# A change to a kernel

A Trainium2 kernel in raw Bass. Each change is traced through the code before it is run; then its result is given, and at the end why.

## The inputs

From the reference program:

~~~python
D_MODEL = 1024
BATCH = 1
SEQ = 512
DEPTH = 2
HEAD_DIM = 64
GROUP_HEADS = 4
GROUP_WIDTH = GROUP_HEADS * HEAD_DIM
N_GROUPS = 4
MIX_WIDTH = N_GROUPS * GROUP_WIDTH
BLOCK = 128
NEG_INF = -1e30
FOX_H = GROUP_HEADS
FOX_BIAS_INIT = 3.0
MLA_H = GROUP_HEADS
MLA_Q_RANK = D_MODEL // 4
MLA_KV_RANK = D_MODEL // 8
MLA_NOPE = HEAD_DIM
MLA_ROPE = HEAD_DIM // 2
MLA_V = HEAD_DIM
ROPE_THETA = 10000.0
SB_H = GROUP_HEADS
SWA_H = GROUP_HEADS
SWA_KV_H = 2
WINDOW = 128
D_FF = ((8 * D_MODEL + 767) // 768) * 256
ALPHA = (2.0 * DEPTH) ** 0.25
BETA = (8.0 * DEPTH) ** -0.25
SPLIT_SIZES = (
    FOX_H * HEAD_DIM, FOX_H * HEAD_DIM, FOX_H * HEAD_DIM, FOX_H,
    MLA_Q_RANK, MLA_KV_RANK, MLA_ROPE,
    SB_H * HEAD_DIM, SB_H * HEAD_DIM, SB_H * HEAD_DIM,
    SWA_H * HEAD_DIM, SWA_KV_H * HEAD_DIM, SWA_KV_H * HEAD_DIM,
)
IN_WIDTH = sum(SPLIT_SIZES)
ATT_HEADS = 8
ATT_KV_HEADS = 2
IDX_HEADS = 8
IDX_DIM = 64
TOPK_MAX = 256
Q_BLOCK = 128
RWKV_HEADS = 4
RWKV_HEAD = 64
def setup_inputs(seed=0):
    out = dict(first_inputs(seed))
    for name, value in second_inputs(seed + 1).items():
        if name != "x":
            out[name + "_2"] = value
    return out
def setup_inputs(seed=0):
    import zlib
    import numpy as np
    out = dict(_drawn_inputs(seed))
    spreads = {}
    factors = {'mla_g_q': 5.295,
     'mla_g_kv': 3.622,
     'swa_sinks': 3.17,
     'mix_g': 2.682,
     'att_q_norm_2': 8.0,
     'att_k_norm_2': 8.0,
     'rwkv_a0_2': 3.95,
     'rwkv_gn_w_2': 6.208,
     'rwkv_gn_b_2': 6.321,
     'rwkv_v0_2': 200.0,
     'rwkv_v_down_2': 64.0,
     'rwkv_v_up_2': 64.0,
     'gdn_o_norm_2': 5.386}
    for name, (base, spread) in spreads.items():
        noise = np.random.default_rng([zlib.crc32(name.encode()), seed]).standard_normal(out[name].shape)
        drawn = base * np.exp(spread * noise) if base else spread * noise
        out[name] = __import__('jax').numpy.asarray(drawn.astype(out[name].dtype))
    for name, factor in factors.items():
        out[name] = (out[name] * factor).astype(out[name].dtype)
    return out
~~~

## The kernel

This version passes the check below. Parts that the changes do not touch are left out, as marked.

~~~python
from contextlib import ExitStack
import numpy as np
import concourse.bass as bass
from concourse import mybir
F32 = mybir.dt.float32
FR = mybir.dt.float32r
ALU = mybir.AluOpType
ACT = mybir.ActivationFunctionType
AX_X = mybir.AxisListType.X
P = 128
T = 512
NT = 4
D = 1024
DFF = 2816
NF = DFF // P
ALPHA = 4.0 ** 0.25
NEG = -1e30
SENT = -3e38
WCH = 1024
NRAW = 3
NHL = 3
AHEAD = NHL - 1
C_ID, C_U, C_ONE, C_CM = 0, 128, 256, 384
C_LT, C_PM, C_SM = 512, 640, 768
C_EXTRA = 896
C_AB = C_EXTRA
C_SWA = C_AB + 2
# ... lines 28 to 30 left out
C_BI = C_RP2 + 256
C_BS = C_BI + 128
C_BR = C_BS + 128
C_IND = C_BR + 128
C_LV = C_IND + 2
N2 = C_LV + 12 * 128
def make_consts():
# ... lines 38 to 51 left out
    def rope_tab(half):
        pos = np.arange(T, dtype=f)
        inv = (f(10000.0) ** (-np.arange(half, dtype=f) / f(half))).astype(f)
        ang = (pos[:, None] * inv[None, :]).astype(f)
        cs = np.stack([np.cos(ang), np.sin(ang)], 0).astype(f)
        return cs.reshape(2, NT, P, half).transpose(2, 0, 1, 3).reshape(P, -1)
    c1 = np.concatenate(common + [ab] + swa + [rope_tab(16)], 1)
    same = (r // 64) == (c // 64)
    lv = []
    for k in range(6):
        w = 1 << k
        m = ((r // (2 * w)) == (c // (2 * w))) & ((r // w) % 2 == 0) & ((c // w) % 2 == 1)
        lv.append(m.astype(f))
    for k in range(6):
        lv.append(lv[k].T.copy())
    ind = np.stack([(i < 64), (i >= 64)], 1).astype(f)
    c2 = np.concatenate(common + [rope_tab(32), (same & (r <= c)).astype(f), (same & (r < c)).astype(f),
                                  (same & (r > c)).astype(f), ind] + lv, 1)
    assert c1.shape[1] == N1 and c2.shape[1] == N2
    return np.ascontiguousarray(c1.astype(f)), np.ascontiguousarray(c2.astype(f))
def flat(x):
    if x is None:
        return []
    if isinstance(x, tuple) and len(x) == 2 and isinstance(x[1], int) and isinstance(x[0], str):
        return [x]
    out = []
    for y in x:
        out += flat(y)
    return out
class Queue:
    def __init__(self, name, chain):
        self.name, self.chain = name, chain
        self.ops, self.n, self.pend = [], 0, []
    def after(self, *toks):
        self.pend += flat(toks)
    def __call__(self, fn, *toks, inc=True):
        w = flat(toks) + self.pend
        self.pend = []
        if self.chain and self.n:
            w.append((self.name, self.n))
        if inc:
            self.n += 1
        self.ops.append((fn, w, (self.name, 1) if inc else None))
        return (self.name, self.n)
    def dma(self, sem, count, fn, *toks):
        self.ops.append((fn, flat(toks) + self.pend, (sem, 16)))
        self.pend = []
        count[sem] = count.get(sem, 0) + 16
        return (sem, count[sem])
    def mark(self):
        return (self.name, self.n)
class Slots:
    def __init__(self, bufs):
        self.bufs, self.free, self.held, self.at = bufs, [[] for _ in bufs], [False] * len(bufs), 0
    def take(self):
        i = self.at % len(self.bufs)
        self.at += 1
        assert not self.held[i], "slot held"
        self.held[i] = True
        return i, self.bufs[i], self.free[i]
    def release(self, i, *toks):
        self.held[i] = False
        self.free[i] = flat(toks)
def weight_order(A):
    out = []
    def one(name, l, r0, nk, c0, n):
        M = A[name]
        M = M[l // 2, l % 2] if len(M.shape) == 4 else M[l]
        out.append(((name, l, r0, nk, c0, n), M))
    def f(name, l, c0, n):
        for s in range(n // P):
            one(name, l, 0, 8, c0 + s * P, P)
    def t(name, l, r0, K, c0, n):
        kk = max(1, WCH // n)
        for k0 in range(0, K, kk):
            one(name, l, r0 + k0 * P, min(kk, K - k0), c0, n)
    def ffn(g, u, d, l):
        for grp in range(2):
            for i in range(11):
                f(g, l, (11 * grp + i) * P, P)
                f(u, l, (11 * grp + i) * P, P)
            for half in range(2):
                t(d, l, 11 * grp * P, 11, half * 512, 512)
# ... lines 135 to 159 left out
def build_program(nc, A, out, dbg):
    ctx = ExitStack()
    with ctx:
        sems = {}
        def sem(name):
            if name not in sems:
                sems[name] = ctx.enter_context(nc.semaphore(name))
            return sems[name]
        def sb(name, n, dt=F32):
            return ctx.enter_context(nc.sbuf_tensor(name, [P, n], dt))
        def sb2(*pair):
            with nc.sbuf_tensor(pair[0][0], [P, pair[0][1]], pair[0][2]) as a:
                pass
            b = ctx.enter_context(nc.sbuf_tensor(pair[1][0], [P, pair[1][1]], pair[1][2]))
            assert pair[1][1] >= pair[0][1]
            return a, b
        dcount = {}
        PE, V, S, G, SP = (Queue(n, c) for n, c in
                           (("pe", False), ("dve", True), ("act", True), ("pool", True), ("sp", False)))
        ENG = (PE, V, S, G)
# ... lines 180 to 191 left out
        AR = 13700
        h_T, arena = sb2(("h_T", 11 * 2 * T, FR), ("arena", AR, F32))
        psum = [ctx.enter_context(nc.psum_tensor(f"ps{i}", [P, 512], F32)) for i in range(8)]
        RAW = Slots(wraw)
        HL = Slots(whl)
        PR = Slots(prm)
        B = Slots(psum)
        R = Slots(scr)
        sm_at = [0]
        xtm = x_tm[:, :].rearrange("p (t d) -> p t d", t=NT)
        xTs = x_T[:, :].rearrange("p (c k t) -> p c k t", c=2, k=8)
        xTh, xTl = xTs[:, 0], xTs[:, 1]
        hTs = h_T[:, :].rearrange("p (c f t) -> p c f t", c=2, f=11)
        hTh, hTl = hTs[:, 0], hTs[:, 1]
        mx = mix[:, :].rearrange("p (t d) -> p t d", t=NT)
        ident = con[:, C_ID:C_ID + P]
        uu = con[:, C_U:C_U + P]
        ones = con[:, C_ONE:C_ONE + P]
        cmask = con[:, C_CM:C_CM + P]
        ltm = con[:, C_LT:C_LT + P]
        pmask = con[:, C_PM:C_PM + P]
        smask = con[:, C_SM:C_SM + P]
        def sml():
            sm_at[0] += 1
            o = (sm_at[0] % 64) * 16
            return small[:, o:o + 16]
        def marks():
            return [q.mark() for q in ENG if q.n]
        def barrier():
            m = marks()
            for q in ENG:
                q.after(m)
            return m
        ar_at = [0]
        def take(n, view=None, **kw):
            o = ar_at[0]
            ar_at[0] += n
            assert ar_at[0] <= AR, ar_at[0]
            v = arena[:, o:o + n]
            return v.rearrange(view, **kw) if view else v
        def rget(n, src, view=None):
            i, buf, free = PR.take()
            dst = buf[:, 0:n]
            if view:
                dst = dst.rearrange("p (k n) -> p k n", k=view)
            return i, dst, SP.dma(f"p{i}", dcount, lambda e: e.dma_start(dst, src), free)
        weights = weight_order(A)
        staged = []
        def stage(M, r0, nk, c0, n):
            src = M[r0:r0 + nk * P, c0:c0 + n].rearrange("(k p) n -> p k n", p=P)
            ri, raw, rfree = RAW.take()
            raw = raw[:, 0:nk * n].rearrange("p (k n) -> p k n", k=nk)
            tr = SP.dma(f"w{ri}", dcount, lambda e: e.dma_start(raw, src), rfree)
            i, (wh, wl), free = HL.take()
            wh = wh[:, 0:nk * n].rearrange("p (k n) -> p k n", k=nk)
            wl = wl[:, 0:nk * n].rearrange("p (k n) -> p k n", k=nk)
            t = S(lambda e: e.activation(wh, raw, ACT.Copy), tr, free)
            t = G(lambda e: e.tensor_tensor(wl, raw, wh.bitcast(F32), ALU.subtract), t)
            RAW.release(ri, t)
            staged.append((i, (wh, wl), t))
        wat = [0]
        def wmat(name, l, r0, nk, c0, n):
            assert weights[wat[0]][0] == (name, l, r0, nk, c0, n), (weights[wat[0]][0], (name, l, r0, nk, c0, n))
            wat[0] += 1
            while len(staged) < min(wat[0] + AHEAD, len(weights)):
                nm, M = weights[len(staged)]
                stage(M, *nm[2:])
            return staged[wat[0] - 1]
        def mms(lst, *toks):
            t = None
            for n, (o, l, r, st, sp) in enumerate(lst):
                t = PE(lambda e, o=o, l=l, r=r, st=st, sp=sp: e.matmul(o, l, r, start=st, stop=sp,
                                                                      skip_group_check=True),
                       *(toks if n == 0 else ()), inc=(n == len(lst) - 1))
            return t
        def trs(lst, *toks):
            t = None
            for n, (o, x) in enumerate(lst):
                k = x.shape[0]
                b = x.base_partition() if callable(x.base_partition) else x.base_partition
                t = PE(lambda e, o=o, x=x, k=k: e.transpose(o, x, ident[0:k, 0:k]),
                       *(toks if n == 0 else ()), inc=(n == len(lst) - 1))
            return t
        alt = [0]
        def copy(dst, src, *toks, scale=None, eng=None):
            if eng is None:
                alt[0] += 1
                eng = "S" if alt[0] % 2 else "V"
            if eng == "S":
                if scale is None:
                    return S(lambda e: e.activation(dst, src, ACT.Copy), *toks)
                return S(lambda e: e.activation(dst, src, ACT.Copy, scale=scale), *toks)
            if scale is None:
                return V(lambda e: e.tensor_copy(dst, src), *toks)
            return V(lambda e: e.tensor_scalar(dst, src, scale, None, ALU.mult), *toks)
        def tt(dst, a, b, op, *toks):
            return V(lambda e: e.tensor_tensor(dst, a, b, op), *toks)
        def ts(dst, a, s1, s2, o1, o2, *toks):
            if s2 is None:
                return V(lambda e: e.tensor_scalar(dst, a, s1, None, o1), *toks)
            return V(lambda e: e.tensor_scalar(dst, a, s1, s2, o1, o2), *toks)
        def stt(dst, a, s, b, o1, o2, *toks):
            return V(lambda e: e.scalar_tensor_tensor(out=dst, in0=a, scalar=s, in1=b, op0=o1, op1=o2), *toks)
        def act(dst, src, f, *toks, **kw):
            return S(lambda e: e.activation(dst, src, f, **kw), *toks)
        def red(dst, src, op, *toks, **kw):
            return V(lambda e: e.tensor_reduce(dst, src, AX_X, op, **kw), *toks)
        def rec(dst, src, *toks):
            return V(lambda e: e.reciprocal(dst, src), *toks)
        def vcopy(dst, src, *toks):
            return V(lambda e: e.tensor_copy(dst, src), *toks)
        def memset(dst, v, *toks):
            return V(lambda e: e.memset(dst, v), *toks)
        def rstd(dst, ssq, scale, eps, *toks):
            t = ts(dst, ssq, scale, eps, ALU.mult, ALU.add, *toks)
            t = act(dst, dst, ACT.Sqrt, t)
            return rec(dst, dst, t)
        def bc(ap, shape):
            return ap.broadcast_to(shape)
        def dma_small(batch, dst, src, *toks):
            return S.dma(batch, dcount, lambda e: e.dma_start(dst, src, allow_slow_non_contiguous=True), *toks)
        colat = {}
        coln = [0]
        tcol = None
        def load_cols(name, src, k):
            nonlocal tcol
            o = coln[0]
            coln[0] += k
            assert coln[0] <= 256
            colat[name] = cols[:, o:o + k]
            tcol = dma_small("cols", cols[:, o:o + k], src.rearrange("(k p) -> p k", p=P))
        tcon = S.dma("con", dcount, lambda e: e.dma_start(con[:, 0:N1], A["c_one"]))
        tx = None
        for i in range(NT):
            tx = SP.dma("xin", dcount, lambda e, i=i: e.dma_start(xtm[:, i, :], A["x"][0, i * P:(i + 1) * P, :]))
        for l in range(2):
            load_cols(("gq", l), A["mla_g_q"][l], 2)
            load_cols(("gkv", l), A["mla_g_kv"][l], 1)
            load_cols(("mixg", l), A["mix_g"][l], 8)
            load_cols(("mixn", l), A["mix_norm_2"][l], 8)
            for j in range(2):
# ... lines 333 to 337 left out
        def load_row(batch, src, n, *toks):
            o = pb_at[0]
            pb_at[0] += n
            dst = pbuf[:, o:o + n]
            t = dma_small(batch, dst, src.unsqueeze(0).broadcast_to([P, n]), *toks)
            return dst, t
        def split(h, lo, src, *toks, scale=None):
            t = copy(h, src, *toks, scale=scale, eng="S")
            if scale is None:
                return tt(lo, src, h.bitcast(F32), ALU.subtract, t)
            return stt(lo, src, scale, h.bitcast(F32), ALU.mult, ALU.subtract, t)
        def to_T(src, scale_col, *toks):
            last = []
            for k in range(8):
                i, b, fr = B.take()
                t = trs([(b[:, j * P:(j + 1) * P], src[:, j, k * P:(k + 1) * P]) for j in range(NT)], fr, *toks)
                sc = None if scale_col is None else scale_col[:, k:k + 1]
                t = split(xTh[:, k, :], xTl[:, k, :], b[:, :], t, scale=sc)
                B.release(i, t)
                last.append(t)
            return last
        def proj_F(M, c0, rd):
            wi, (wh, wl), tw = wmat(*M, 0, 8, c0, P)
            i, b, fr = B.take()
            lst = []
            for k in range(8):
                lst += [(b[:, :], wh[:, k, :], xTh[:, k, :], k == 0, False),
                        (b[:, :], wh[:, k, :], xTl[:, k, :], False, False),
                        (b[:, :], wl[:, k, :], xTh[:, k, :], False, k == 7)]
            t = mms(lst, fr, tw, rd)
            HL.release(wi, t)
            return i, b, t
        def proj_T(M, r0, K, c0, n, lh, ll, rd, finish):
            bks = [B.take() for _ in range(NT)]
            kk = max(1, WCH // n)
            for k0 in range(0, K, kk):
                nk = min(kk, K - k0)
                wi, (wh, wl), tw = wmat(*M, r0 + k0 * P, nk, c0, n)
                lst = []
                for q in range(nk):
                    k = k0 + q
                    for j in range(NT):
                        o = bks[j][1][:, 0:n]
                        xh, xl = lh[:, k, j * P:(j + 1) * P], ll[:, k, j * P:(j + 1) * P]
                        lst += [(o, xh, wh[:, q, :], k == 0, False), (o, xh, wl[:, q, :], False, False),
                                (o, xl, wh[:, q, :], False, k == K - 1)]
                t = mms(lst, tw, rd, [b[2] for b in bks] if k0 == 0 else None)
                HL.release(wi, t)
            last = []
            for j in range(NT):
                tf = finish(j, bks[j][1], t)
                B.release(bks[j][0], tf)
                last.append(tf)
            return last
        def proj_s(w, tw, n, tile, rd, K, src):
            i, b, fr = B.take()
            t = mms([(b[:, 0:n], src[:, k, tile * P:(tile + 1) * P], w[:, k, 0:n], k == 0, k == K - 1)
                     for k in range(K)], fr, tw, rd)
            return i, b, t
        def rms_norm_T(gcol, *toks):
            ss = sml()
            for i in range(NT):
                t = act(mx[:, i, :], xtm[:, i, :], ACT.Square, *toks, accum_out=ss[:, i:i + 1])
            rr = sml()
            t = rstd(rr[:, 0:NT], ss[:, 0:NT], 1.0 / D, 1e-6, t)
            for i in range(NT):
                t = ts(mx[:, i, :], xtm[:, i, :], rr[:, i:i + 1], None, ALU.mult, None, t)
            return to_T(mx, gcol, t, tcol)
        def layer_norm(gsrc, bsrc, *toks):
            gi, gw, tg = rget(D, gsrc.unsqueeze(0).broadcast_to([P, D]))
            bi, bw, tb = rget(D, bsrc.unsqueeze(0).broadcast_to([P, D]))
            st, mv = [], sml()
            for i in range(NT):
                s = sml()
                for j in range(2):
                    V(lambda e, s=s, i=i, j=j: e.bn_stats(s[:, 6 * j:6 * j + 6], xtm[:, i, j * 512:(j + 1) * 512]),
                      *toks)
                t = V(lambda e, s=s, i=i: e.bn_aggr(mv[:, 2 * i:2 * i + 2], s[:, 0:12]))
            rr = sml()
            t = rstd(rr[:, 0:NT], mv[:, 1:2 * NT:2], 1.0, 1e-5, t)
            for i in range(NT):
                t = ts(xtm[:, i, :], xtm[:, i, :], mv[:, 2 * i:2 * i + 1], rr[:, i:i + 1], ALU.subtract, ALU.mult, t)
                t = tt(xtm[:, i, :], xtm[:, i, :], gw, ALU.mult, tg)
                t = tt(xtm[:, i, :], xtm[:, i, :], bw, ALU.add, tb)
            PR.release(gi, t)
            PR.release(bi, t)
            return t
        def ffn(Wg, Wu, Wd, rd, finish):
            last = None
            for grp in range(2):
                th = None
                for f in range(11):
                    c0 = (11 * grp + f) * P
                    bi, bg, t1 = proj_F(Wg, c0, rd)
                    bj, bu, t2 = proj_F(Wu, c0, rd)
                    ri, sg, rf = R.take()
                    t = act(sg[:, :], bg[:, :], ACT.Sigmoid, t1, rf)
                    t = tt(sg[:, :], sg[:, :], bg[:, :], ALU.mult, t)
                    B.release(bi, t)
                    t = tt(sg[:, :], sg[:, :], bu[:, :], ALU.mult, t2)
                    B.release(bj, t)
                    th = split(hTh[:, f, :], hTl[:, f, :], sg[:, :], t)
                    R.release(ri, th)
                for half in range(2):
                    last = proj_T(Wd, 11 * grp * P, 11, half * 512, 512, hTh, hTl, [th, last],
                                  lambda j, b, t, half=half, grp=grp: finish(j, half, grp, b, t))
            return last
        def run(gens, depth):
            live = []
            gens = list(gens)
            while gens or live:
                if gens:
                    live.append(gens.pop(0))
                for g in list(live):
                    try:
                        next(g)
                    except StopIteration:
                        live.remove(g)
        def softmax_unit(tile, nk, qk, vs, dst, *toks, mask=None, sink=None):
            bi, b, fr = B.take()
            t = mms([(b[:, c0:c1], l, r, n == 0, n == len(qk) - 1) for n, (c0, c1, l, r) in enumerate(qk)], fr, *toks)
            yield
            m = sml()
            pi, pbf, pf = R.take()
            if mask is not None:
                t = tt(pbf[:, 0:nk], b[:, 0:nk], mask, ALU.add, t, pf)
                B.release(bi, t)
                t = red(m[:, 0:1], pbf[:, 0:nk], ALU.max, t, negate=True)
                src = pbf
            else:
                src = b
                if sink is not None:
                    t = red(m[:, 2:3], b[:, 0:nk], ALU.max, t)
                    t = ts(m[:, 0:1], m[:, 2:3], sink, -1.0, ALU.max, ALU.mult, t)
                else:
                    t = red(m[:, 0:1], b[:, 0:nk], ALU.max, t, negate=True)
            te = act(pbf[:, 0:nk], src[:, 0:nk], ACT.Exp, t, pf, bias=m[:, 0:1], accum_out=m[:, 1:2])
            if mask is None:
                B.release(bi, te)
            if sink is not None:
                t = act(m[:, 3:4], sink, ACT.Exp, te, bias=m[:, 0:1])
                t = tt(m[:, 1:2], m[:, 1:2], m[:, 3:4], ALU.add, t)
            else:
                t = te
            tr = rec(m[:, 4:5], m[:, 1:2], t)
            yield
            nb = nk // P
            ti, tb, tf = B.take()
            t = trs([(tb[:, j * P:(j + 1) * P], pbf[:, j * P:(j + 1) * P]) for j in range(nb)], tf, te)
            R.release(pi, t)
            qi, qb, qf = R.take()
            t = copy(qb[:, 0:nk], tb[:, 0:nk], t, qf)
            B.release(ti, t)
            yield
            oi, ob, of = B.take()
            t = mms([(ob[:, 0:64], qb[:, j * P:(j + 1) * P], vs[j], j == 0, j == nb - 1) for j in range(nb)], of, t)
            R.release(qi, t)
            t = ts(dst, ob[:, 0:64], m[:, 4:5], None, ALU.mult, None, t, tr)
            B.release(oi, t)
        def hb(h):
            return slice((h % 2) * 64, (h % 2) * 64 + 64)
        def debug(name, ap, *toks):
            if name in dbg:
                d = dbg[name]
                S.dma("dbg", dcount, lambda e: e.dma_start(d, ap), marks())
                for q in ENG:
                    q.after(("dbg", dcount["dbg"]))
        tx_in = [tx]
        t = to_T(xtm, None, tx, tcon)
        for l in range(2):
            barrier()
            ar_at[0] = 0
            pb_at[0] = 0
            win = ("w_in", l)
            bn = f"pb1{l}"
            fb, tp = load_row(bn, A["fox_b_f"][l], 4, marks())
            snk, tp = load_row(bn, A["swa_sinks"][l], 4)
            fq = take(2 * T, "p (k t) -> p k t", k=2)
            fk = take(2 * T, "p (k t) -> p k t", k=2)
            fv = take(4 * 260, "p (t n) -> p t n", t=4)
            def load_F(c0, n, dst, scale=None):
                for s in range(n // P):
                    i, b, t = proj_F(win, c0 + s * P, None)
                    B.release(i, copy(dst[:, s, :], b[:, :], t, scale=scale))
            def load_T(c0, n, dst):
                proj_T(win, 0, 8, c0, n, xTh, xTl, None,
                       lambda j, b, t: copy(dst[:, j, 0:n], b[:, 0:n], t))
            load_F(0, 256, fq, 0.125)
            load_F(256, 256, fk)
            load_T(512, 260, fv)
            g1 = sml()
            g2 = sml()
            g3 = sml()
            def v44(x):
                return x.rearrange("p (t h) -> p t h", t=4)
            t = tt(v44(g1), fv[:, :, 256:260], bc(fb.unsqueeze(1), [P, 4, 4]), ALU.add, marks(), tp)
            t = ts(g2, g1, -1.0, None, ALU.mult, None)
            t = tt(g2, g2, g1, ALU.max)
# ... lines 536 to 539 left out
            LQ = take(4 * 2 * 128, "p (t a c) -> p t a c", t=4, a=2)
            LK = take(4 * 2 * 128, "p (t a c) -> p t a c", t=4, a=2)
            AQ = take(2 * T, "p (a t) -> p a t", a=2)
            AK = take(2 * T, "p (a t) -> p a t", a=2)
# ... lines 544 to 558 left out
            def fox_unit(h, i):
                a, nk = h // 2, (i + 1) * P
                qk = [(0, nk, fq[hb(h), a, i * P:nk], fk[hb(h), a, 0:nk]),
                      (0, nk, AQ[hb(h), a, i * P:nk], AK[hb(h), a, 0:nk]),
                      (i * P, nk, ident, cmask)]
                return softmax_unit(i, nk, qk, [fv[:, j, h * 64:h * 64 + 64] for j in range(i + 1)],
                                    mx[:, i, h * 64:h * 64 + 64], t)
# ... lines 566 to 617 left out
            def rope(x1, x2, cs, sn, tmp, shape):
                a, b_, c_, d_ = tmp
                tt(a, x1, cs, ALU.mult, marks())
                tt(b_, x2, sn, ALU.mult)
                tt(c_, x1, sn, ALU.mult)
                tt(d_, x2, cs, ALU.mult)
                tt(x1, a, b_, ALU.subtract)
                return tt(x2, c_, d_, ALU.add)
# ... lines 626 to 642 left out
            def mla_unit(h, i):
                nk = (i + 1) * P
                qk = [(0, nk, qTh[0:96, h, i * P:nk], kTh[0:96, h, 0:nk]), (i * P, nk, ident, cmask)]
                return softmax_unit(i, nk, qk, [vtm[:, j, h * 64:h * 64 + 64] for j in range(i + 1)],
                                    mx[:, i, 256 + h * 64:256 + h * 64 + 64], t)
# ... lines 648 to 655 left out
            ZS, SS = Slots(zbuf), Slots(spbuf)
# ... lines 657 to 660 left out
            def blk(s, c):
                if s == c:
                    return s * P
                return {0: 512, 2: 896, 1: 1024}[s] + (c - s - 1) * P
            def stick_unit(h):
                a = h // 2
                zi, z, zf = ZS.take()
                si, sp, sf = SS.take()
                tz = []
                parts = [(0, [(s, s, s + 1) for s in range(4)]), (512, [(0, 1, 4), (2, 3, 4)]), (1024, [(1, 2, 4)])]
                for base, ents in parts:
                    bi, b, fr = B.take()
                    wdt = sum((c1 - c0) * P for _, c0, c1 in ents)
                    t1 = mms([(b[:, blk(s, c0) - base:blk(s, c0) - base + (c1 - c0) * P], sk[hb(h), a, s * P:(s + 1) * P],
                               sq[hb(h), a, c0 * P:c1 * P], True, True) for s, c0, c1 in ents], fr, t)
                    t2 = copy(z[:, base:base + wdt], b[:, 0:wdt], t1, zf)
                    B.release(bi, t2)
                    tz.append(t2)
                yield
                t1 = act(sp[:, :], z[:, :], ACT.Abs, tz, sf)
                t1 = act(sp[:, :], sp[:, :], ACT.Exp, scale=-1.0)
                t1 = act(sp[:, :], sp[:, :], ACT.Ln, bias=1.0)
                t1 = stt(sp[:, :], z[:, :], 0.0, sp[:, :], ALU.max, ALU.add, t1)
                sd = sp[:, 0:512].rearrange("p (s c) -> p s c", s=4)
                tsp = tt(sd, sd, bc(smask.unsqueeze(1), [P, 4, P]), ALU.mult)
                yield
                te = []
                for base, ents in parts:
                    bi, b, fr = B.take()
                    lst = []
                    for s, c0, c1 in ents:
                        for c in range(c0, c1):
                            o = b[:, blk(s, c) - base:blk(s, c) - base + P]
                            if s == c:
                                lst.append((o, ident, pmask, True, False))
                            for j in range(s, c + 1):
                                lst.append((o, ltm if j == s else ones, sp[:, blk(j, c):blk(j, c) + P],
                                            s != c and j == s, j == c))
                    wdt = sum((c1 - c0) * P for _, c0, c1 in ents)
                    t1 = mms(lst, fr, tsp)
                    t2 = tt(z[:, base:base + wdt], z[:, base:base + wdt], b[:, 0:wdt], ALU.subtract, t1)
                    B.release(bi, t2)
                SS.release(si, t1)
                te = act(z[:, :], z[:, :], ACT.Exp, t2)
                yield
                bi, b, fr = B.take()
                t1 = mms([(b[:, c * 64:c * 64 + 64], z[:, blk(s, c):blk(s, c) + P], sv[:, s, h * 64:h * 64 + 64],
                           s == 0, s == c) for c in range(4) for s in range(c + 1)], fr, te)
                ZS.release(zi, t1)
                t2 = copy(mx[:, :, 512 + h * 64:512 + h * 64 + 64], b[:, 0:256].rearrange("p (c d) -> p c d", c=4), t1)
                B.release(bi, t2)
            run([stick_unit(h) for h in range(4)], 4)
            barrier()
# ... lines 714 to 725 left out
            def swa_unit(h, i):
                a, g = h // 2, h // 2
                j0 = max(i - 1, 0)
                nk = (i + 1 - j0) * P
                so = C_SWA + 256 * h
                qk = [(0, nk, wq[hb(h), a, i * P:(i + 1) * P], wk[hb(h), g, j0 * P:(i + 1) * P]),
                      (0, nk, ident, con[:, so + 256 - nk:so + 256])]
                return softmax_unit(i, nk, qk, [wv[:, j, g * 64:g * 64 + 64] for j in range(j0, i + 1)],
                                    mx[:, i, 768 + h * 64:768 + h * 64 + 64], t, tp, sink=snk[:, h:h + 1])
            run([swa_unit(h, i) for h in range(4) for i in range(4)], 4)
            barrier()
            debug(f"mix{l}", mix[:, :])
            ss = sml()
            ri, rb, rf = R.take()
            for i in range(NT):
                for g in range(4):
                    t = act(rb[:, 0:256], mx[:, i, g * 256:(g + 1) * 256], ACT.Square, rf,
                            accum_out=ss[:, 4 * i + g:4 * i + g + 1])
            R.release(ri, t)
            rr = sml()
            t = rstd(rr, ss, 1.0 / 256, 1e-6, t)
            for i in range(NT):
                m4 = mx[:, i, :].rearrange("p (g d) -> p g d", g=4)
                t = tt(m4, m4, bc(rr[:, 4 * i:4 * i + 4].unsqueeze(2), [P, 4, 256]), ALU.mult, t)
            t = to_T(mx, colat[("mixg", l)], t, tcol)
            def add_y(j, half, b, t):
                xs = xtm[:, j, half * 512:(half + 1) * 512]
                return stt(xs, xs, ALPHA, b[:, :], ALU.mult, ALU.add, t)
            for half in range(2):
                t2 = proj_T(("w_o", l), 0, 8, half * 512, 512, xTh, xTl, t,
                            lambda j, b, t, half=half: add_y(j, half, b, t))
            t = layer_norm(A["ln1_g"][l], A["ln1_b"][l], t2)
            debug(f"x1{l}", x_tm[:, :])
            t = to_T(xtm, None, t)
            def fin1(i, half, grp, b, t):
                xs = xtm[:, i, half * 512:(half + 1) * 512]
                return stt(xs, xs, 1.0 if grp else ALPHA, b[:, :], ALU.mult, ALU.add, t)
            barrier()
            t = ffn(("w_gate", l), ("w_up", l), ("w_down", l), t, fin1)
            t = layer_norm(A["ln2_g"][l], A["ln2_b"][l], t)
            debug(f"x2{l}", x_tm[:, :])
            if l == 0:
                t = to_T(xtm, None, t)
        def fin2(i, half, grp, b, t):
            xs = xtm[:, i, half * 512:(half + 1) * 512]
            return stt(xs, b[:, :], 0.5, xs, ALU.mult, ALU.add, t)
        m = barrier()
        t = S.dma("con2", dcount, lambda e: e.dma_start(con[:, 0:N2], A["c_two"]), m)
        for q in ENG:
            q.after(t)
        rope_c = con[:, C_RP2:C_RP2 + 128].rearrange("p (t n) -> p t n", t=4)
        rope_s = con[:, C_RP2 + 128:C_RP2 + 256].rearrange("p (t n) -> p t n", t=4)
# ... lines 778 to 783 left out
        def h64(ap, n):
            return ap.rearrange("p (h d) -> p h d", h=n)
        for l in range(2):
# ... lines 787 to 791 left out
            for nm, src, n in ([(k, A[f"rwkv_{k}_2"][l], 256) for k in ("w0", "a0", "k_k", "k_a")] +
                               [("r_k", A["rwkv_r_k_2"][l].rearrange("h d -> (h d)"), 256),
                                ("gn_w", A["rwkv_gn_w_2"][l], 256), ("gn_b", A["rwkv_gn_b_2"][l], 256)] +
                               ([("v0", A["rwkv_v0_2"][0], 256)] if l else []) +
                               [("qn", A["att_q_norm_2"][l], 64), ("kn", A["att_k_norm_2"][l], 64),
                                ("on", A["gdn_o_norm_2"][l], 64), ("al", A["gdn_a_log_2"][l], 4),
# ... lines 798 to 813 left out
            def load_F2(c0, n, dst, s0):
                for s in range(n // P):
                    i, b, t = proj_F(win, c0 + s * P, None)
                    B.release(i, copy(dst[:, s0 + s, :], b[:, :], t))
            def load_T2(c0, n, dst, o2):
                proj_T(win, 0, 8, c0, n, xTh, xTl, None,
                       lambda j, b, t: copy(dst[:, j, o2:o2 + n], b[:, 0:n], t))
# ... lines 821 to 885 left out
                def top8(acc, m8):
                    V(lambda e: e.max(m8[:, 0:8], acc))
                    V(lambda e: e.match_replace(acc, m8[:, 0:8], acc, SENT))
# ... lines 889 to 893 left out
            def dsa_unit(h, i):
                nk = (i + 1) * P
                qk = [(0, nk, qT[hb(h), h // 2, i * P:nk], kd[hb(h), h // 4, 0:nk])]
                mask = None
                if i == 0:
                    qk.append((0, P, ident, cmask))
                else:
                    mask = msk[:, i - 1, 0:nk]
                g = h // 4
                return softmax_unit(i, nk, qk, [pa[:, j, 640 + g * 64:704 + g * 64] for j in range(i + 1)],
                                    mx[:, i, h * 64:h * 64 + 64], t, mask=mask)
# ... lines 905 to 975 left out
            for _ in range(8):
                stock.append((R.bufs[_][:, :], []))
            for n, w_ in enumerate(prm):
                stock += [(w_[:, 0:512], []), (w_[:, 512:1024], [])]
            for n, w_ in enumerate(wraw):
                stock += [(w_[:, 0:512], RAW.free[n]), (w_[:, 512:1024], RAW.free[n])]
            def get():
                buf, fr = stock.pop(0)
                V.after(fr)
                S.after(fr)
                return buf
            def put(*bufs):
                m = marks()
                for b_ in bufs:
                    stock.append((b_, m))
            def vs():
                return [V.mark(), S.mark()]
            mcur = [0]
            mdone = [None]
            def rec_tile(j):
                js = slice(j * P, (j + 1) * P)
                RK, VV, QK = get(), get(), get()
                for dst, srcs in ((RK, [hbT[:, a, js] for a in range(4)]),
                                  (VV, [hbT[:, 4, js], hbT[:, 5, js], gT[:, 4, js], gT[:, 5, js]]),
                                  (QK, [gT[:, a, js] for a in range(4)])):
                    i, b, fr = B.take()
                    t1 = trs([(b[:, n * P:(n + 1) * P], s) for n, s in enumerate(srcs)], fr)
                    t2 = copy(dst, b[:, :], t1)
                    B.release(i, t2)
                LW, UA = get(), get()
# ... lines 1006 to 1008 left out
                t1 = mms([(b1[:, 0:256], hbT[0:32, 6, js], lora[0:32, :], True, True)] +
                         ([(b1[:, 256:512], vz[0:32, js], vup[0:32, :], True, True)] if l else []), f1, tl)
                t2 = mms([(b2[:, 0:256], hbT[32:64, 6, js], lora[32:64, :], True, True)], f2)
                t3 = mms([(b3[:, 0:256], hbT[64:128, 6, js], lora[64:128, :], True, True)], f3)
# ... lines 1013 to 1019 left out
                GG = K3[:, 256:512]
# ... lines 1021 to 1030 left out
                KB, BK = get(), get()
# ... lines 1032 to 1130 left out
                DT, DN = get(), get()
# ... lines 1132 to 1139 left out
                RW = [get() for _ in range(4)]
# ... lines 1141 to 1150 left out
                NR, NG = get(), get()
# ... lines 1152 to 1165 left out
                PN = [get(), get()]
# ... lines 1167 to 1180 left out
                def lv(k, tr):
                    o = C_LV + (k + 6 * tr) * P
                    return bc(con[:, o:o + P].unsqueeze(1), [P, 4, P])
                def v4(ap):
                    return ap.rearrange("p (h n) -> p h n", h=4)
# ... lines 1186 to 1227 left out
                X, WT = get(), get()
# ... lines 1229 to 1240 left out
                UN = UNs[j % 2]
                tm_ = [vs(), mdone[0]]
                m0s = []
                for e_ in range(2):
                    rs = slice(64 * e_, 64 * e_ + 64)
                    M = Ms[mcur[0] % 4]
# ... lines 1247 to 1250 left out
                    for par in range(2):
                        i, b, fr = B.take()
                        lst = []
                        for q in range(4):
                            h = 2 * q + par
                            TT_ = (DR if h < 4 else DG)[:, (h % 4) * P + 64 * e_:(h % 4) * P + 64 * e_ + 64]
# ... lines 1257 to 1279 left out
                Y = get()
# ... lines 1281 to 1321 left out
                tt(yr, yr, rows["gn_b"], ALU.add)
                tt(h64(tmp2[:, 0:256], 4), h64(v_, 4), bc(bon[:, 0:4].unsqueeze(2), [P, 4, 64]), ALU.mult)
                tt(yr, yr, tmp2[:, 0:256], ALU.add)
                tt(mx[:, j, 512:768], yr, GG, ALU.mult)
                tt(h64(yg, 4), h64(yg, 4), bc(rows["on"].unsqueeze(1), [P, 4, 64]), ALU.mult)
                tt(tmp[:, 0:256], tmp[:, 0:256], gz[:, j, 0:256], ALU.mult)
                tt(mx[:, j, 768:1024], yg, tmp[:, 0:256], ALU.mult)
                put(Y, tmp, tmp2, VV, K3)
            tiles = [rec_tile(j) for j in range(4)]
            def ready(g):
                return next(g) is True
            while not ready(tiles[0]):
                pass
            for j in range(4):
                done, made = False, j == 3
                while not (done and made):
                    if not done:
                        done = next(tiles[j], "end") == "end"
                    if not made:
                        made = ready(tiles[j + 1])
            assert len(stock) == 34 + len(extra)
            for n in range(NRAW):
                RAW.free[n] = marks()
            for n in range(2):
                PR.free[n] = marks()
            barrier()
            debug(f"my{l}", mix[:, :])
            t = to_T(mx, None)
            for half in range(2):
                t2 = proj_T(("w_out_2", l), 0, 8, half * 512, 512, xTh, xTl, t,
                            lambda j, b, t, half=half: tt(xtm[:, j, half * 512:(half + 1) * 512],
                                                          xtm[:, j, half * 512:(half + 1) * 512], b[:, :],
                                                          ALU.add, t))
            debug(f"xb{l}", x_tm[:, :])
            barrier()
            t = rms_norm_T(colat[("ffn", l, 1)], marks())
            barrier()
            t = ffn(("ffn_w_gate_2", 2 * l + 1), ("ffn_w_up_2", 2 * l + 1), ("ffn_w_down_2", 2 * l + 1), t, fin2)
        for i in range(NT):
            t = SP.dma("out", dcount, lambda e, i=i: e.dma_start(out[0, i * P:(i + 1) * P, :], xtm[:, i, :]), marks())
        SP.ops.append((None, [t], None))
        if "dbg" in dcount:
            SP.ops.append((None, [("dbg", dcount["dbg"])], None))
        for q in ENG + (SP,):
            for fn, w, inc in q.ops:
                for s, v in w:
                    sem(s)
# ... lines 1369 to 1371 left out
        def play(q):
            def body(e):
                seen = {}
                for fn, w, inc in q.ops:
                    need = {}
                    for s, v in w:
# ... lines 1378 to 1392 left out
_INS = ['x', 'w_in', 'fox_b_f', 'mla_g_q', 'mla_g_kv', 'mla_w_uq', 'mla_w_ukv', 'swa_sinks', 'mix_g', 'w_o',
# ... lines 1394 to 1398 left out
_DBG = []
def kernel(**inputs):
# ... lines 1401 to 1407 left out
    for name in _INS + ["c_one", "c_two"]:
        a = c1 if name == "c_one" else c2 if name == "c_two" else _np.ascontiguousarray(inputs[name])
        arrays[f"in_{name}_dram"] = a
        aps[name] = nc.dram_tensor(f"in_{name}_dram", a.shape, _mybir.dt.from_np(a.dtype), kind="ExternalInput").ap()
    out = nc.dram_tensor("out_0_dram", (1, T, D), F32, kind="ExternalOutput").ap()
    dbg = {n: nc.dram_tensor(f"dbg_{n}", (P, w), F32, kind="ExternalOutput").ap() for n, w in _DBG}
# ... lines 1414 to 1420 left out
~~~

## The check

Each version is built for the chip and then run in the instruction-level simulator with its race detector on. The run must end, and the outputs must be finite and agree with the reference within bounds. A version can fail by a data race, a semaphore race, a deadlock, NaN or inf, wrong values, a read of memory that it has not written, or a refusal by the build. The simulator fills memory that was never written with NaN and refuses most reads of bytes that still belong to an earlier tile.

## Change 1, to the kernel above

~~~diff
--- before.py
+++ after.py
@@ -81,14 +81,15 @@
 class Queue:
     def __init__(self, name, chain):
         self.name, self.chain = name, chain
-        self.ops, self.n, self.pend = [], 0, []
+        self.ops, self.n, self.pend, self.base = [], 0, [], None
     def after(self, *toks):
         self.pend += flat(toks)
     def __call__(self, fn, *toks, inc=True):
         w = flat(toks) + self.pend
         self.pend = []
-        if self.chain and self.n:
-            w.append((self.name, self.n))
+        own = self.n if self.base is None else self.base
+        if self.chain and own:
+            w.append((self.name, own))
         if inc:
             self.n += 1
         self.ops.append((fn, w, (self.name, 1) if inc else None))
@@ -100,6 +101,10 @@
         return (sem, count[sem])
     def mark(self):
         return (self.name, self.n)
+    def loose(self):
+        self.base = self.n
+    def tight(self):
+        self.base = None
 class Slots:
     def __init__(self, bufs):
         self.bufs, self.free, self.held, self.at = bufs, [[] for _ in bufs], [False] * len(bufs), 0
@@ -217,6 +222,9 @@
             return small[:, o:o + 16]
         def marks():
             return [q.mark() for q in ENG if q.n]
+        def loosen(on=True):
+            for q in (V, S):
+                q.loose() if on else q.tight()
         def barrier():
             m = marks()
             for q in ENG:
@@ -348,13 +356,26 @@
             return stt(lo, src, scale, h.bitcast(F32), ALU.mult, ALU.subtract, t)
         def to_T(src, scale_col, *toks):
             last = []
-            for k in range(8):
-                i, b, fr = B.take()
-                t = trs([(b[:, j * P:(j + 1) * P], src[:, j, k * P:(k + 1) * P]) for j in range(NT)], fr, *toks)
-                sc = None if scale_col is None else scale_col[:, k:k + 1]
-                t = split(xTh[:, k, :], xTl[:, k, :], b[:, :], t, scale=sc)
-                B.release(i, t)
-                last.append(t)
+            for j in range(NT):
+                for c in range(2):
+                    i, b, fr = B.take()
+                    t = trs([(b[:, q * P:(q + 1) * P], src[:, j, (4 * c + q) * P:(4 * c + q + 1) * P])
+                             for q in range(4)], fr, toks[j])
+                    v4_ = b[:, :].rearrange("p (q n) -> p q n", q=4)
+                    oh = xTh[:, 4 * c:4 * c + 4, j * P:(j + 1) * P]
+                    ol = xTl[:, 4 * c:4 * c + 4, j * P:(j + 1) * P]
+                    if scale_col is None:
+                        t = split(oh, ol, v4_, t)
+                        B.release(i, t)
+                    else:
+                        ri, rb, rf = R.take()
+                        r4 = rb[:, :].rearrange("p (q n) -> p q n", q=4)
+                        t = tt(r4, v4_, bc(scale_col[:, 4 * c:4 * c + 4].unsqueeze(2), [P, 4, P]), ALU.mult,
+                               t, rf, tcol)
+                        B.release(i, t)
+                        t = split(oh, ol, r4, t)
+                        R.release(ri, t)
+                    last.append(t)
             return last
         def proj_F(M, c0, rd):
             wi, (wh, wl), tw = wmat(*M, 0, 8, c0, P)
@@ -395,35 +416,39 @@
                      for k in range(K)], fr, tw, rd)
             return i, b, t
         def rms_norm_T(gcol, *toks):
-            ss = sml()
+            loosen()
+            ss, rr = sml(), sml()
+            done = []
             for i in range(NT):
                 t = act(mx[:, i, :], xtm[:, i, :], ACT.Square, *toks, accum_out=ss[:, i:i + 1])
-            rr = sml()
-            t = rstd(rr[:, 0:NT], ss[:, 0:NT], 1.0 / D, 1e-6, t)
-            for i in range(NT):
-                t = ts(mx[:, i, :], xtm[:, i, :], rr[:, i:i + 1], None, ALU.mult, None, t)
-            return to_T(mx, gcol, t, tcol)
+                t = rstd(rr[:, i:i + 1], ss[:, i:i + 1], 1.0 / D, 1e-6, t)
+                done.append(ts(mx[:, i, :], xtm[:, i, :], rr[:, i:i + 1], None, ALU.mult, None, t))
+            t = to_T(mx, gcol, *done)
+            loosen(False)
+            return t
         def layer_norm(gsrc, bsrc, *toks):
             gi, gw, tg = rget(D, gsrc.unsqueeze(0).broadcast_to([P, D]))
             bi, bw, tb = rget(D, bsrc.unsqueeze(0).broadcast_to([P, D]))
-            st, mv = [], sml()
+            loosen()
+            done = []
             for i in range(NT):
-                s = sml()
+                s, mv, rr = sml(), sml(), sml()
                 for j in range(2):
-                    V(lambda e, s=s, i=i, j=j: e.bn_stats(s[:, 6 * j:6 * j + 6], xtm[:, i, j * 512:(j + 1) * 512]),
-                      *toks)
-                t = V(lambda e, s=s, i=i: e.bn_aggr(mv[:, 2 * i:2 * i + 2], s[:, 0:12]))
-            rr = sml()
-            t = rstd(rr[:, 0:NT], mv[:, 1:2 * NT:2], 1.0, 1e-5, t)
-            for i in range(NT):
-                t = ts(xtm[:, i, :], xtm[:, i, :], mv[:, 2 * i:2 * i + 1], rr[:, i:i + 1], ALU.subtract, ALU.mult, t)
-                t = tt(xtm[:, i, :], xtm[:, i, :], gw, ALU.mult, tg)
-                t = tt(xtm[:, i, :], xtm[:, i, :], bw, ALU.add, tb)
-            PR.release(gi, t)
-            PR.release(bi, t)
-            return t
+                    t = V(lambda e, s=s, i=i, j=j: e.bn_stats(s[:, 6 * j:6 * j + 6],
+                                                              xtm[:, i, j * 512:(j + 1) * 512]), *toks)
+                t = V(lambda e, s=s, mv=mv: e.bn_aggr(mv[:, 0:2], s[:, 0:12]), t)
+                t = rstd(rr[:, 0:1], mv[:, 1:2], 1.0, 1e-5, t)
+                t = ts(xtm[:, i, :], xtm[:, i, :], mv[:, 0:1], rr[:, 0:1], ALU.subtract, ALU.mult, t)
+                t = tt(xtm[:, i, :], xtm[:, i, :], gw, ALU.mult, tg, t)
+                t = G(lambda e, i=i, bw=bw: e.tensor_tensor(xtm[:, i, :], xtm[:, i, :], bw, ALU.add), tb, t)
+                done.append(t)
+            PR.release(gi, done)
+            PR.release(bi, done)
+            loosen(False)
+            return done
         def ffn(Wg, Wu, Wd, rd, finish):
             last = None
+            loosen()
             for grp in range(2):
                 th = None
                 for f in range(11):
@@ -441,10 +466,12 @@
                 for half in range(2):
                     last = proj_T(Wd, 11 * grp * P, 11, half * 512, 512, hTh, hTl, [th, last],
                                   lambda j, b, t, half=half, grp=grp: finish(j, half, grp, b, t))
+            loosen(False)
             return last
         def run(gens, depth):
             live = []
             gens = list(gens)
+            loosen()
             while gens or live:
                 if gens:
                     live.append(gens.pop(0))
@@ -453,6 +480,7 @@
                         next(g)
                     except StopIteration:
                         live.remove(g)
+            loosen(False)
         def softmax_unit(tile, nk, qk, vs, dst, *toks, mask=None, sink=None):
             bi, b, fr = B.take()
             t = mms([(b[:, c0:c1], l, r, n == 0, n == len(qk) - 1) for n, (c0, c1, l, r) in enumerate(qk)], fr, *toks)
@@ -503,7 +531,7 @@
                 for q in ENG:
                     q.after(("dbg", dcount["dbg"]))
         tx_in = [tx]
-        t = to_T(xtm, None, tx, tcon)
+        t = to_T(xtm, None, *[[tx, tcon]] * 4)
         for l in range(2):
             barrier()
             ar_at[0] = 0
@@ -678,11 +706,11 @@
                     tz.append(t2)
                 yield
                 t1 = act(sp[:, :], z[:, :], ACT.Abs, tz, sf)
-                t1 = act(sp[:, :], sp[:, :], ACT.Exp, scale=-1.0)
-                t1 = act(sp[:, :], sp[:, :], ACT.Ln, bias=1.0)
+                t1 = act(sp[:, :], sp[:, :], ACT.Exp, t1, scale=-1.0)
+                t1 = act(sp[:, :], sp[:, :], ACT.Ln, t1, bias=1.0)
                 t1 = stt(sp[:, :], z[:, :], 0.0, sp[:, :], ALU.max, ALU.add, t1)
                 sd = sp[:, 0:512].rearrange("p (s c) -> p s c", s=4)
-                tsp = tt(sd, sd, bc(smask.unsqueeze(1), [P, 4, P]), ALU.mult)
+                tsp = tt(sd, sd, bc(smask.unsqueeze(1), [P, 4, P]), ALU.mult, t1)
                 yield
                 te = []
                 for base, ents in parts:
@@ -700,8 +728,9 @@
                     t1 = mms(lst, fr, tsp)
                     t2 = tt(z[:, base:base + wdt], z[:, base:base + wdt], b[:, 0:wdt], ALU.subtract, t1)
                     B.release(bi, t2)
+                    te.append(t2)
                 SS.release(si, t1)
-                te = act(z[:, :], z[:, :], ACT.Exp, t2)
+                te = act(z[:, :], z[:, :], ACT.Exp, te)
                 yield
                 bi, b, fr = B.take()
                 t1 = mms([(b[:, c * 64:c * 64 + 64], z[:, blk(s, c):blk(s, c) + P], sv[:, s, h * 64:h * 64 + 64],
@@ -742,12 +771,12 @@
                     t = act(rb[:, 0:256], mx[:, i, g * 256:(g + 1) * 256], ACT.Square, rf,
                             accum_out=ss[:, 4 * i + g:4 * i + g + 1])
             R.release(ri, t)
-            rr = sml()
+            rr, done = sml(), []
             t = rstd(rr, ss, 1.0 / 256, 1e-6, t)
             for i in range(NT):
                 m4 = mx[:, i, :].rearrange("p (g d) -> p g d", g=4)
-                t = tt(m4, m4, bc(rr[:, 4 * i:4 * i + 4].unsqueeze(2), [P, 4, 256]), ALU.mult, t)
-            t = to_T(mx, colat[("mixg", l)], t, tcol)
+                done.append(tt(m4, m4, bc(rr[:, 4 * i:4 * i + 4].unsqueeze(2), [P, 4, 256]), ALU.mult, t))
+            t = to_T(mx, colat[("mixg", l)], *done)
             def add_y(j, half, b, t):
                 xs = xtm[:, j, half * 512:(half + 1) * 512]
                 return stt(xs, xs, ALPHA, b[:, :], ALU.mult, ALU.add, t)
@@ -756,7 +785,7 @@
                             lambda j, b, t, half=half: add_y(j, half, b, t))
             t = layer_norm(A["ln1_g"][l], A["ln1_b"][l], t2)
             debug(f"x1{l}", x_tm[:, :])
-            t = to_T(xtm, None, t)
+            t = to_T(xtm, None, *t)
             def fin1(i, half, grp, b, t):
                 xs = xtm[:, i, half * 512:(half + 1) * 512]
                 return stt(xs, xs, 1.0 if grp else ALPHA, b[:, :], ALU.mult, ALU.add, t)
@@ -765,7 +794,7 @@
             t = layer_norm(A["ln2_g"][l], A["ln2_b"][l], t)
             debug(f"x2{l}", x_tm[:, :])
             if l == 0:
-                t = to_T(xtm, None, t)
+                t = to_T(xtm, None, *t)
         def fin2(i, half, grp, b, t):
             xs = xtm[:, i, half * 512:(half + 1) * 512]
             return stt(xs, b[:, :], 0.5, xs, ALU.mult, ALU.add, t)
@@ -990,6 +1019,11 @@
                     stock.append((b_, m))
             def vs():
                 return [V.mark(), S.mark()]
+            def gp(dst, a, b, op, *toks):
+                return G(lambda e: e.tensor_tensor(dst, a, b, op), *toks)
+            def both(*toks):
+                V.after(*toks)
+                G.after(*toks)
             mcur = [0]
             mdone = [None]
             def rec_tile(j):
@@ -1346,7 +1380,7 @@
                 PR.free[n] = marks()
             barrier()
             debug(f"my{l}", mix[:, :])
-            t = to_T(mx, None)
+            t = to_T(mx, None, None, None, None, None)
             for half in range(2):
                 t2 = proj_T(("w_out_2", l), 0, 8, half * 512, 512, xTh, xTl, t,
                             lambda j, b, t, half=half: tt(xtm[:, j, half * 512:(half + 1) * 512],
~~~

### Trace

1. The diff, hunk by hunk.
- `Queue`: new `base`, `loose`, `tight`. The own-queue wait becomes `own = self.n if self.base is None else self.base`.
- `loosen()` applies this to V and S.
- `to_T`: loops over 4 tiles × 2 column halves; one B bank each, one R slot if scaled; takes `toks[j]`.
- `rms_norm_T`, `layer_norm`: loosened, per-tile statistics; the bias add moves to G; list results.
- `ffn`, `run`: `loosen()` at entry, `loosen(False)` at exit; bodies unchanged.
- `stick_unit`: tokens `t1` added, `te` collected as a list.
- Mix norm and `to_T` callers: per-tile tokens. `gp`, `both`: defined; no printed use.

2. What does loosening remove? Say V has n = 100 at `loose()`. Ops 101, 102 and 103 each append only `("dve", 100)`. Op 102 no longer waits for 101 unless a token says so. Waits on other queues are still met in issue order, since an instruction whose wait is unmet holds back those behind it on a FIFO engine. So only dependencies from V to V and S to S need new tokens. For that case the Trainium skill says VectorE's pipeline drain does not make a same-engine read-after-write safe, and that a semaphore is needed.

3. Does a `barrier()` just before a loosened region get lost? `after` attaches the marks to the first following op only. For `barrier()` then `ffn`, that op waits on all four engines and later ops on its queue sit behind it. `base` equals the mark for the own engine. The barrier still holds.

4. `to_T`, j=0, c=0: four transposes fill one bank with 4×128 fp32 columns, 2 KiB. `oh` is `xTh[:, 0:4, 0:128]`, matching `v4_` at [128, 4, 128]. Last trip j=3, c=1 writes k=4..7, columns 384:512. All 8 × 512 positions are written once. On the scaled path V multiplies after `t, rf, tcol`; S copies after V's token; V subtracts after S's token, which transitively covers the multiply's write of `r4`. R is released on that subtract. Operands are PSUM or SBUF on V and S, which is legal. Callers supply four tokens: `*[[tx, tcon]] * 4` gives four, `*done` and `*t` four, and the final `None` ×4 flattens to nothing after a `barrier()`.

5. `rms_norm_T`: Square writes `mx` and `ss[i]` on S. `rstd` does V `ts` on S's token, S `Sqrt` on V's, V `rec` on S's. The following `ts` takes the `rec` token. Every link carries a token. The dumped Square in `mx[:, i, :]` precedes the overwrite through the same chain.

6. `layer_norm`, i=0: two `bn_stats` write `s[0:6]` and `s[6:12]`; `bn_aggr` waits on the second token, and the count on one semaphore covers the first. `rstd` follows with tokens, the subtract with `t`, the multiply with `tg, t`. G waits `tb, t`, reads SBUF only, and is still chained. Both PR slots are released on all G tokens. Is `xtm` later read by V before G finishes? The residual in `fin1` sits after `barrier()`, and the next layer also starts with one. Twelve `sml` slots per call do not wrap the 64. Closed.

7. `softmax_unit` under `run`. Mask path: `tt` into `pbf`, then `red` with `t`. Sink path: `red` into `m[2]`, then `ts` with `t`. `te` waits on the max. The sink Exp takes `te`; the sum takes its token; `rec` takes `t`; the final `ts` takes `t, tr`. Each same-engine read is named. Statistics slots: 16 units in `fox` and `swa`, below 64; the count for the sparse run is not fully printed.

8. `stick_unit`: Abs → Exp → Ln now carry `t1` each; `stt` waits on Ln; the in-place mask multiply carries `t1`. The subtraction into `z` reads values that copies wrote, perhaps on V: Abs waited on all of `tz`, and PE waited on `tsp`, so they are complete. `te` as a list covers the three subtractions, including any S reader of them. Closed.

9. `ffn`, whose body got no token. For f=0, with V at n=100 on entry and no other V op traced between:
- `t = act(sg[:, :], bg[:, :], ACT.Sigmoid, t1, rf)` on S.
- `t = tt(sg[:, :], sg[:, :], bg[:, :], ALU.mult, t)`: V op 101, waits on S and dve ≥ 100; writes `sg`.
- `t = tt(sg[:, :], sg[:, :], bu[:, :], ALU.mult, t2)`: V op 102, waits on `t2` and dve ≥ 100; reads and writes `sg`.

Does `t2` imply op 101? It is the PE token of `proj_F(Wu, ...)`, whose matmuls wait on a bank's free list, the weights and `rd`. None of those for this f names op 101. `B.release(bi, t)` only affects a later holder of that bank. The `stage` calls inside `proj_F` enter S and G, not V. `pend` on V is empty here.

So op 102 reads 512 columns of `sg` with nothing ordering it behind op 101's write, and also writes the same bytes. Before the change the chain appended `("dve", 101)`. The same pair recurs for all 11 f, both groups and every `ffn` call.

10. Rest of `ffn`: `split` waits on `t` (op 102) through S, and `lo` waits on S. `finish` for group 1 reads `xtm` written in group 0; its PE token follows `last`, so that is ordered. Only the `sg` pair is bare.

11. Left-out lines of `play` turn tokens into waits; the list for op 102 simply lacks dve ≥ 101, so printed code decides. Ranking: the unordered `sg` access arises on every schedule, first in layer 0's `ffn`, after attention regions that trace clean. Wrong numbers could be a consequence on a chip, but the race detector should report first. The forecast is a data race on `sg` between two consecutive Vector multiplies.

Verdict before the run: it fails with a data race (chance of passing: 6 in 100).

### Result

The version failed with a data race.

~~~text
RaceCondition: Single-core race (core 0)
READ(scr1) without proper synchronization with prior op WRITE(scr1) which is DVE instruction #389, but this READ is only synchronized with DVE instructions through #388.
Prior Instruction I-20144 : DVE TensorTensor wait:S[pool]>=35 out=[dt.float32@scr1_set:[[512, 128], [1, 512]]] in=[dt.float32@scr1_set:[[512, 128], [1, 512]], dt.float32@ps7_set:[[512, 128], [1, 512]]] op=AluOpType.mult  update:S[dve]++1
Current Instruction I-20146 : DVE TensorTensor wait:S[pe]>=248 out=[dt.float32@scr1_set:[[512, 128], [1, 512]]] in=[dt.float32@scr1_set:[[512, 128], [1, 512]], dt.float32@ps0_set:[[512, 128], [1, 512]]] op=AluOpType.mult  update:S[dve]++1
~~~

## Trying a fix

Step 9 found this fault. The READ of `scr1` is the `bu` multiply, waiting on pe 248; the prior WRITE is the `bg` multiply, DVE #389. The base is 388, so the second multiply must also wait on the first one's token `t`.

~~~diff
--- before.py
+++ after.py
@@ -460,5 +460,5 @@
                     t = tt(sg[:, :], sg[:, :], bg[:, :], ALU.mult, t)
                     B.release(bi, t)
-                    t = tt(sg[:, :], sg[:, :], bu[:, :], ALU.mult, t2)
+                    t = tt(sg[:, :], sg[:, :], bu[:, :], ALU.mult, t2, t)
                     B.release(bj, t)
                     th = split(hTh[:, f, :], hTl[:, f, :], sg[:, :], t)
~~~

The second multiply now waits for the first one's count, and `split` already waits for the second, so every link on `sg` carries a token in both groups and all `ffn` calls. The wait points backwards, so it adds no deadlock, and no space is added. The main risk is a hidden fault in the second half, where left-out lines, such as the callers of `top8`, may run loosened; the printed loosened regions otherwise trace clean. Chance of passing: 88 in 100.

The patched version passed the check.

The pass confirms that the missing token was the fault: naming the `bg` multiply's token restores the order, in the simulator only, as the patched version was not run on a chip. The patch cures the fault and adds no more order than the data needs. It gives up only the freedom of the second multiply to start before the first has finished; `loosen()` stays everywhere. The left-out callers of `top8`, named as a risk, raised no fault.

## Why change 1 failed

The deciding rule comes from the message, and the Trainium skill's VectorE page agrees that VectorE's automatic pipeline drain does not make the pair safe: a same-engine read-after-write on VectorE needs a wait or an explicit drain. Before the change, `w.append((self.name, self.n))` supplied that wait here. Harm on a chip is possible but not shown for this pair: the second multiply starts its read at column 0, and its PE wait may often hide the race.

The trace in hindsight. Step 9 decided it and holds. Its n = 100 was illustrative, and the numbers in the message follow the same pattern. Step 7 left the slot count of the sparse run open, since those lines are left out, and step 11 took the unseen `play` on trust; the message bears out the missing wait. "Layer 0's `ffn`" remains likely, as the message names no layer. The patched version's pass supports steps 4 to 8 in the simulator: `to_T`, the norms and `stick_unit` needed no further token.

To carry over. When a queue's automatic wait on its own previous op is removed over a region, list every pair of same-engine ops inside it that touch the same bytes and of which at least one writes them, above all in bodies that the diff leaves untouched, and check that the second op is handed the first one's token or one that implies it.
